# A change to a kernel

A Trainium2 kernel in raw Bass. Each change is traced through the code before it is run; then its result is given, and at the end why.

## The inputs

From the reference program:

~~~python
D_MODEL = 1024
BATCH = 1
SEQ = 1024
DEPTH = 1
N_MIXERS = 2
N_HGRN = (DEPTH + N_MIXERS - 1) // N_MIXERS
N_CONV = DEPTH // N_MIXERS
HGRN_EXPAND = 128
HGRN_HEADS = D_MODEL // HGRN_EXPAND
HGRN_DK = HGRN_EXPAND
HGRN_FDIM = HGRN_HEADS * HGRN_DK
HGRN_DV = D_MODEL // HGRN_HEADS
HGRN_CHUNK = 64
CONV_WIDTH = 31
FFN_CONV_WIDTH = 3
D_FF = 2816
N_MOD = 6
EPS = 1e-6
kernel_name = "hybrid_hgrn2_conformer_convffn_adaln"
_drawn_inputs = setup_inputs
def setup_inputs(seed: int = 0) -> dict:
    key = jax.random.key(seed)
    ks = jax.random.split(key, 24)
    D, F = D_MODEL, D_FF
    nrm = lambda k, shape, s: jax.random.normal(k, shape, jnp.float32) * s
    return {
        "x": nrm(ks[0], (BATCH, SEQ, D), 1.0),
        "c": nrm(ks[1], (BATCH, D), 1.0),
        "ada_w": nrm(ks[2], (DEPTH, D, N_MOD * D), 0.5 * D ** -0.5),
        "ada_b": nrm(ks[3], (DEPTH, N_MOD * D), 0.02),
        "pre_mix_g": 1.0 + nrm(ks[4], (DEPTH, D), 0.02),
        "post_mix_g": 1.0 + nrm(ks[5], (DEPTH, D), 0.02),
        "pre_ffn_g": 1.0 + nrm(ks[6], (DEPTH, D), 0.02),
        "post_ffn_g": 1.0 + nrm(ks[7], (DEPTH, D), 0.02),
        "hgrn_w_in": nrm(ks[8], (N_HGRN, D, 2 * HGRN_FDIM + 2 * D), D ** -0.5),
        "hgrn_lb_logits": nrm(ks[9], (DEPTH + 1, HGRN_FDIM), 1.0),
        "hgrn_gnorm_g": 1.0 + nrm(ks[10], (N_HGRN, HGRN_DV), 0.02),
        "hgrn_w_out": nrm(ks[11], (N_HGRN, D, D), D ** -0.5),
        "conv_w_in": nrm(ks[12], (N_CONV, D, 2 * D), D ** -0.5),
        "conv_b_in": nrm(ks[13], (N_CONV, 2 * D), 0.02),
        "conv_dw_w": nrm(ks[14], (N_CONV, CONV_WIDTH, D), CONV_WIDTH ** -0.5),
        "conv_dw_b": nrm(ks[15], (N_CONV, D), 0.02),
        "conv_ln_g": 1.0 + nrm(ks[16], (N_CONV, D), 0.02),
        "conv_ln_b": nrm(ks[17], (N_CONV, D), 0.02),
        "conv_w_out": nrm(ks[18], (N_CONV, D, D), D ** -0.5),
        "conv_b_out": nrm(ks[19], (N_CONV, D), 0.02),
        "ffn_w_up": nrm(ks[20], (DEPTH, D, 2 * F), D ** -0.5),
        "ffn_dw_w": nrm(ks[21], (DEPTH, FFN_CONV_WIDTH, 2 * F), FFN_CONV_WIDTH ** -0.5),
        "ffn_dw_b": nrm(ks[22], (DEPTH, 2 * F), 0.02),
        "ffn_w_down": nrm(ks[23], (DEPTH, F, D), F ** -0.5),
    }
def setup_inputs(seed=0):
    import zlib
    import numpy as np
    out = dict(_drawn_inputs(seed))
    spreads = {}
    factors = {'pre_mix_g': 7.453,
     'post_mix_g': 8.0,
     'pre_ffn_g': 20.739,
     'post_ffn_g': 34.09,
     'hgrn_gnorm_g': 8.0,
     'ffn_dw_b': 21.505}
    for name, (base, spread) in spreads.items():
        noise = np.random.default_rng([zlib.crc32(name.encode()), seed]).standard_normal(out[name].shape)
        drawn = base * np.exp(spread * noise) if base else spread * noise
        out[name] = __import__('jax').numpy.asarray(drawn.astype(out[name].dtype))
    for name, factor in factors.items():
        out[name] = (out[name] * factor).astype(out[name].dtype)
    return out
~~~

## The kernel

This version passes the check below. Parts that the changes do not touch are left out, as marked.

~~~python
from contextlib import ExitStack
import concourse.bass as bass
from concourse import mybir
ALU = mybir.AluOpType
ACT = mybir.ActivationFunctionType
F32 = mybir.dt.float32
F32R = mybir.dt.float32r
I32 = mybir.dt.int32
AX_X = mybir.AxisListType.X
P = 128
EPS = 1e-6
BANK = 512
class Tally:
    def __init__(self):
        self.base, self.n = 0, 0
# ... lines 16 to 19 left out
    def now(self):
        return self.base + self.n
    def restart(self, base):
        self.base, self.n = base, 0
def hybrid_layer(nc, x, c, ada_w, ada_b, pre_mix_g, post_mix_g, pre_ffn_g, post_ffn_g,
                 w_in, lb_logits, gnorm_g, w_out, w_up, dw_w, dw_b, w_down, out):
    T, D = x.shape[1], x.shape[2]
    NT = T // P
    KD = D // P
    H = KD
    F = w_down.shape[1]
    FT = F // P
    TH = T // BANK
    LEVELS = 7
    AC = BANK
    JH = KD // 2
    START_PIECES = 2 * D // AC
    PIECES = 6 * D // AC - START_PIECES
    CP = AC // P
    assert T == 1024 and D == 1024 and FT * P == F and NT == 8 and TH == 2 and PIECES == H
    x_rows = x.rearrange("b (n p) d -> (b n) p d", p=P)
    out_rows = out.rearrange("b (n p) d -> (b n) p d", p=P)
# ... lines 42 to 45 left out
    w_down_rows = w_down.rearrange("l (k p) n -> (l k) p n", p=P)
    Q_COL, F_COL, I_COL, G_COL = 0, D, 2 * D, 3 * D
    x1_rows = nc.dram_tensor("x_after_mixer", (NT, P, D), F32, kind="Internal").ap()
    ctx = ExitStack()
    with ctx:
        def sb(name, shape, dt=F32, where=None):
            return (where or ctx).enter_context(nc.sbuf_tensor(name, shape, dt))
        def sem(name):
            return ctx.enter_context(nc.semaphore(name))
# ... lines 55 to 57 left out
        minus_half = sb("minus_half", [P, 8])
# ... lines 59 to 68 left out
        tiny = sb("tiny", [P, 8, 8])
        stat = sb("stat", [P, 8, 8])
        mod_rows = sb("mod_rows", [P, 4, D])
# ... lines 72 to 99 left out
        START_COLS = [v * D + r * AC for r in range(2) for v in range(2)]
# ... lines 101 to 105 left out
        h_f32 = [q_dec[:, 0:BANK], q_dec[:, BANK:T],
# ... lines 107 to 109 left out
        slabs = sb("slabs", [P, 3, D], F32, project)
        WO_EARLY = 5
        wo_early = sb("wo_early", [P, WO_EARLY, 2, D], F32R, project)
        o_split = sb("o_split", [P, 2, 2, KD // 2, P], F32R, project)
        wo_late = sb("wo_late", [P, KD - WO_EARLY, 2, D], F32R, project)
        norm_tile = slabs[:, 0, :]
        def wo_split(k, part):
            return wo_early[:, k, part, :] if k < WO_EARLY else wo_late[:, k - WO_EARLY, part, :]
        project.close()
        mixer.close()
        up = ExitStack()
        up_split = sb("up_split", [P, 2, 2, KD, P], F32R, up)
        up_raw = sb("up_raw", [P, 2, KD, P], F32, up)
        act = sb("act", [P, FT, T], F32, up)
        conv_a, conv_b, sig_a = mod_rows[:, 0, :], mod_rows[:, 1, :], mod_rows[:, 2, :]
        up.close()
        early.close()
        down = ExitStack()
# ... lines 128 to 137 stand in the diff
        UNITS = [(r * (KD // 2) + n, half) for r in range(2) for half in range(2) for n in range(KD // 2)]
        UNIT_BANK = [4, 5, 6, 2, 3] + [4 + u % 3 for u in range(NT + KD - 5)]
        UNIT_BEFORE = [max([v for v in range(u) if UNIT_BANK[v] == UNIT_BANK[u]], default=None)
                       for u in range(NT + KD)]
        vec_in = sem("vec_in")
        dw_in = sem("dw_in")
        x_in = [sem(f"x_in{i}") for i in range(NT)]
        w_in_arrived = [sem(f"w_in_arrived{s}") for s in range(2)]
        start_in = [sem(f"start_in{m}") for m in range(2 * START_PIECES)]
        ada_in = [sem(f"ada_in{s}") for s in range(2)]
        post_in = sem("post_in")
        wo_in = [sem(f"wo_in{s}") for s in range(2)]
        xt_in = [sem(f"xt_in{u}") for u in range(2)]
# ... lines 151 to 158 stand in the diff
        dve_own = sem("dve_own")
        vecs_turned = sem("vecs_turned")
        dw_turned = sem("dw_turned")
        vecs_copied = sem("vecs_copied")
        lb_shifted = sem("lb_shifted")
        lb_exp = sem("lb_exp")
        c_sig = sem("c_sig")
        x_squared = sem("x_squared")
        x_mean = sem("x_mean")
        x_normed = sem("x_normed")
        x_turned = sem("x_turned")
        h_scaled = sem("h_scaled")
        h_split = sem("h_split")
        cond_made = sem("cond_made")
        start_summed = sem("start_summed")
        start_rowed = sem("start_rowed")
        start_copied = sem("start_copied")
        start_turned = sem("start_turned")
# ... lines 177 to 213 left out
        x1_mean = sem("x1_mean")
        x1_normed = sem("x1_normed")
        x1_turned = sem("x1_turned")
        h2_scaled = sem("h2_scaled")
        h2_split = sem("h2_split")
        up_hi = [sem(f"up_hi{s}") for s in range(2)]
        up_lo = [sem(f"up_lo{s}") for s in range(2)]
        upped = [sem(f"upped{s}") for s in range(2)]
        tap0 = [sem(f"tap0{s}") for s in range(2)]
        conved = [sem(f"conved{s}") for s in range(2)]
        a_sig = sem("a_sig")
        gated = sem("gated")
        a_hi = sem("a_hi")
        a_lo = sem("a_lo")
        wd_hi = sem("wd_hi")
        wd_lo = sem("wd_lo")
        downed = sem("downed")
# ... lines 231 to 236 stand in the diff
        block = ctx.enter_context(nc.Block())
        @block.sync
        def _(sp):
            for i, rows in enumerate((c, pre_mix_g, pre_ffn_g)):
                sp.dma_start(vec_rows[i * KD:(i + 1) * KD, :],
                             rows.rearrange("a (k p) -> (a k) p", p=P)).then_inc(vec_in, 16)
            sp.dma_start(vec_rows[3 * KD:5 * KD, :],
                         lb_logits.rearrange("a (k p) -> (a k) p", p=P)).then_inc(vec_in, 16)
            sp.dma_start(vec_rows[5 * KD:7 * KD, :],
                         ada_b[:, 0:2 * D].rearrange("a (k p) -> (a k) p", p=P)).then_inc(vec_in, 16)
            sp.dma_start(vec_rows[7 * KD:VR, :], gnorm_g).then_inc(vec_in, 16)
            sp.dma_start(dw_rows[:, 0:3, :], dw_w.rearrange("a t (n p) -> n (a t) p", p=P)).then_inc(dw_in, 16)
            sp.dma_start(dw_rows[:, 3, :], dw_b.rearrange("a (n p) -> (a n) p", p=P)).then_inc(dw_in, 16)
            def load_w(n, col):
                sp.dma_start(w_raw[:, n % 2, :, :], w_in_cols[:, :, col]).then_inc(w_in_arrived[n % 2], 16)
            def load_piece(p):
                for s in range(2):
# ... lines 254 to 280 left out
            with sp.Fori(0, H - 1) as h:
# ... lines 282 to 292 left out
            for k in range(KD):
# ... lines 294 to 296 left out
                if k == 1:
                    sp.dma_start(slabs[:, 0, :], post_mix_g.broadcast_to((P, D))).then_inc(post_in, 16)
                if k == 3:
                    sp.wait_ge(mods_made, 1)
                    sp.dma_start(slabs[:, 0, :], post_ffn_g.broadcast_to((P, D))).then_inc(post_in, 16)
            sp.wait_ge(wo_lo, KD)
            sp.dma_start(slabs[:, 1, :], x_rows[0]).then_inc(xt_in[0], 16)
            sp.dma_start(slabs[:, 2, :], x_rows[1]).then_inc(xt_in[1], 16)
            with sp.Fori(0, NT // 2 - 1) as ii:
                for u in range(2):
                    sp.wait_ge(x1_made, 2 * ii + u + 1)
                    sp.dma_start(x1_rows[2 * ii + u], mod_rows[:, 1 + u, :]).then_inc(x1_stored[u], 16)
                    sp.dma_start(slabs[:, 1 + u, :], x_rows[2 * ii + u + 2]).then_inc(xt_in[u], 16)
            sp.wait_ge(o_lo[1], NT)
            sp.dma_start(up_raw[:, 0, :, :], w_up_cols[:, :, 0:P]).then_inc(up_in[0], 16)
            sp.dma_start(up_raw[:, 1, :, :], w_up_cols[:, :, F:F + P]).then_inc(up_in[1], 16)
            for u in range(2):
                sp.wait_ge(x1_made, NT - 1 + u)
                sp.dma_start(x1_rows[NT - 2 + u], mod_rows[:, 1 + u, :]).then_inc(x1_stored[u], 16)
            with sp.Fori(0, FT - 1) as j:
                for s in range(2):
                    sp.wait_ge(up_lo[s], j + 1)
                    sp.dma_start(up_raw[:, s, :, :],
                                 w_up_cols[:, :, bass.ds(s * F + P + j * P, P)]).then_inc(up_in[s], 16)
# ... lines 321 to 329 stand in the diff
                    sp.dma_start(wd_raw[:, s, :], w_down_rows[4 * m + s, :, 0:BANK]).then_inc(wd_in[s], 16)
            for s in range(2):
                sp.wait_ge(wd_lo, FT + s - 5)
                sp.dma_start(wd_raw[:, s, :], w_down_rows[FT - 2 + s, :, 0:BANK]).then_inc(wd_in[s], 16)
# ... lines 334 to 350 stand in the diff
            pool.memset(ident[:, :], 0.0).then_inc(pool_own, own.up())
            pool.memset(level_mask[:, :, :], 1.0).then_inc(pool_own, own.up())
            pool.memset(ones[:, :], 1.0).then_inc(consts_made, 1)
            pool.memset(minus_half[:, :], -0.5).then_inc(consts_made, 1)
            pool.wait_ge(pool_own, own.now)
            pool.affine_select(out=ident[:, :], in_=ident[:, :], compare_op=ALU.not_equal, fill=1.0, base=0,
                               pattern=[[-1, P]], channel_multiplier=1).then_inc(consts_made, 1)
            for j in range(LEVELS):
                half = 1 << j
                m = level_mask[:, j, :].rearrange("p (n w) -> p n w", w=half)
                blocks = P // (2 * half)
                pool.affine_select(out=m, in_=m, compare_op=ALU.is_ge, fill=0.0, base=0,
                                   pattern=[[-2 * half, blocks], [0, half]],
                                   channel_multiplier=1).then_inc(pool_own, own.up())
                pool.wait_ge(pool_own, own.now)
                pool.affine_select(out=m, in_=m, compare_op=ALU.is_ge, fill=0.0, base=half - 1,
                                   pattern=[[2 * half, blocks], [0, half]],
                                   channel_multiplier=-1).then_inc(consts_made, 1)
            pool.memset(scores[:, :], 0.0).then_inc(consts_made, 1)
            pool.wait_ge(consts_made, 2)
            for r in range(2):
                some = slice(r * (NT // 2), (r + 1) * (NT // 2))
                pool.wait_ge(x_mean, r + 1)
                pool.tensor_tensor(stat[:, 0, some], tiny[:, 0, some], minus_half[:, 0:NT // 2],
                                   ALU.pow).then_inc(rooted, 1)
            with pool.Fori(0, H) as h:
                pool.wait_ge(o_mean, h + 1)
                pool.tensor_tensor(stat[:, 1, :], tiny[:, 1, :], minus_half[:, :], ALU.pow).then_inc(rooted, 1)
            with pool.Fori(0, NT) as i:
                pool.wait_ge(y_mean, i + 1)
                pool.tensor_tensor(stat[:, 2, 0:1], tiny[:, 2, 0:1], minus_half[:, 0:1],
                                   ALU.pow).then_inc(rooted, 1)
# ... lines 383 to 391 stand in the diff
            for i in range(NT):
                sa.wait_ge(x_in[i], 16)
                if i > 0:
                    sa.wait_ge(x_squared, i)
                sa.activation(pair(0), x_sb[:, i, :], ACT.Square,
                              accum_out=tiny[:, 5, i:i + 1]).then_inc(x_squared, 1)
                if i == 1:
                    sa.wait_ge(lb_shifted, 1)
                    sa.activation(stat[:, 5:7, :], stat[:, 5:7, :], ACT.Exp).then_inc(lb_exp, 1)
                    sa.activation(cond[:, :], vec_cols[:, 0:KD], ACT.Sigmoid).then_inc(c_sig, 1)
            def split_w(n, s, load):
                sa.wait_ge(w_in_arrived[s], 16 * load)
                if not isinstance(n, int) or n >= 2:
                    sa.wait_ge(projected, n - 1)
                sa.activation(w_split[:, s, 0, :, :], w_raw[:, s, :, :], ACT.Copy).then_inc(w_hi, 1)
            def ada_row(p, dst):
                sa.wait_ge(ada_spread, p + 1)
                sa.activation(mod_flat[:, bass.ts(dst, AC)], ps[:, 6, :], ACT.Copy).then_inc(ada_rowed, 1)
            def copy_start(p):
                sa.wait_ge(start_rowed, p + 1)
                sa.activation(start_row, ps[0:1, 7, :], ACT.Copy).then_inc(start_copied, 1)
# ... lines 413 to 415 left out
            for u, (k, half) in enumerate(UNITS):
# ... lines 417 to 421 left out
                for dst in (h_f32[u % 4], hT[:, 0, k, 0:BANK])[:2 - half]:
                    last = sa.activation(dst, ps[:, UNIT_BANK[u], :], ACT.Identity, bias=mix_shift[:, k:k + 1],
# ... lines 424 to 452 left out
            def head_square(h):
                sa.wait_ge(o_ready, h + 1)
                sa.activation(tok[:, :, :].rearrange("p n d -> p (n d)"), pair(3), ACT.Square).then_inc(o_squared, 1)
            sigmoid_f(0)
            split_w(2, 0, 2)
            with sa.Fori(0, H - 1) as h:
# ... lines 459 to 489 left out
            def square_y(i, u):
                sa.wait_ge(o_used[1], i + 1)
                sa.activation(pair(3), pair(u), ACT.Square, accum_out=tiny[:, 6, 0:1]).then_inc(y_squared, 1)
# ... lines 493 to 498 left out
            def norm_x1(i, u):
                sa.wait_ge(x1_made, i + 1)
                sa.activation(pair(3), mod_rows[:, 1 + u, :], ACT.Square,
                              accum_out=tiny[:, 7, 0:1]).then_inc(x1_squared, 1)
# ... lines 503 to 505 left out
                sa.activation(norm_tile, mod_rows[:, 1 + u, :], ACT.Copy,
                              scale=stat[:, 3, 0:1]).then_inc(x1_normed, 1)
# ... lines 508 to 526 left out
            with sa.Fori(1, NT // 2 - 1) as ii:
# ... lines 528 to 552 left out
            for u in range(2):
                sa.wait_ge(x1_stored[u], 16 * NT // 2)
            first_tap(0, 0, conv_a)
            split_up(1, 0)
            sigmoid_a(0)
            first_tap(0, 1, conv_b)
            split_up(1, 1)
            with sa.Fori(1, FT - 1) as j:
                first_tap(j, 0, conv_a)
                split_up(j + 1, 0)
                sigmoid_a(j)
                first_tap(j, 1, conv_b)
                split_up(j + 1, 1)
            first_tap(FT - 1, 0, conv_a)
            sigmoid_a(FT - 1)
            def split_down(kk, k, r, load, freed=lambda kk: kk - 1):
                s = r % 2
                if freed:
                    sa.wait_ge(downed, freed(kk))
                sa.activation(a_split[:, s, 0, :], act[:, k, :], ACT.Copy).then_inc(a_hi, 1)
                sa.wait_ge(wd_in[r], 16 * load)
# ... lines 574 to 580 stand in the diff
            split_down(0, 0, 0, 1, None)
            split_down(1, 1, 1, 1, None)
            first_tap(FT - 1, 1, conv_b)
            split_down(2, 2, 2, 1)
            split_down(3, 3, 3, 1)
            with sa.Fori(1, FT // 4) as m:
                for r in range(4):
                    split_down(4 * m + r, 4 * m + r, r, m + 1)
            sa.wait_ge(gated, FT)
            split_down(FT - 2, FT - 2, 0, FT // 4 + 1)
            split_down(FT - 1, FT - 1, 1, FT // 4 + 1)
            split_down(FT, 0, 2, FT // 4 + 1)
            for t in range(NT):
                square_out(0, t)
            split_down(FT + 1, 1, 3, FT // 4 + 1, None)
            with sa.Fori(0, FT // 4) as m:
                for r in range(4):
# ... lines 598 to 605 stand in the diff
            own = Tally()
            def link(ins):
                ins.then_inc(dve_own, own.up())
                ve.wait_ge(dve_own, own.now)
            ve.wait_ge(vecs_turned, 1)
            ve.tensor_copy(vec_cols[:, :], ps[:, 4, 0:VR]).then_inc(vecs_copied, 1)
            ve.wait_ge(vecs_copied, 1)
            l0, l1 = vec_cols[:, 3 * KD:4 * KD], vec_cols[:, 4 * KD:5 * KD]
            e0, e1 = stat[:, 5, :], stat[:, 6, :]
            link(ve.tensor_tensor(stat[:, 7, :], l0, l1, ALU.max))
            ve.tensor_tensor(e0, l0, stat[:, 7, :], ALU.subtract)
            ve.tensor_tensor(e1, l1, stat[:, 7, :], ALU.subtract).then_inc(lb_shifted, 1)
            ve.wait_ge(dw_turned, 1)
            ve.tensor_copy(dw_cols[:, :, :].rearrange("p t n -> p (t n)"), ps[:, 5, 0:8 * FT]).then_inc(vecs_copied, 1)
            ve.wait_ge(lb_exp, 1)
            link(ve.tensor_tensor(stat[:, 7, :], e0, e1, ALU.add))
            link(ve.reciprocal(stat[:, 7, :], stat[:, 7, :]))
            link(ve.tensor_tensor(low[:, :], e0, stat[:, 7, :], ALU.mult))
            ve.tensor_scalar(high[:, :], low[:, :], -1.0, 1.0, ALU.mult, ALU.add)
            ve.wait_ge(c_sig, 1)
            ve.tensor_tensor(cond[:, :], cond[:, :], vec_cols[:, 0:KD], ALU.mult).then_inc(cond_made, 1)
            ve.wait_ge(cond_made, 1)
            for r in range(2):
                some = slice(r * (NT // 2), (r + 1) * (NT // 2))
                ve.wait_ge(x_squared, (r + 1) * (NT // 2))
                ve.tensor_scalar(tiny[:, 0, some], tiny[:, 5, some], 1.0 / D, EPS,
                                 ALU.mult, ALU.add).then_inc(x_mean, 1)
                ve.wait_ge(rooted, r + 1)
                for i in range(r * (NT // 2), (r + 1) * (NT // 2)):
                    ve.tensor_scalar(x_sb[:, i, :], x_sb[:, i, :], stat[:, 0, i:i + 1], None,
                                     ALU.mult).then_inc(x_normed, 1)
# ... lines 637 to 640 left out
            def ada_piece(p):
                acc = ada_acc[:, :]
                for s in range(2):
                    ve.wait_ge(ada_in[s], 16 * (s + 1) * (p + 1))
                    for j in range(JH):
                        k = s * JH + j
                        if k == 0:
                            if not isinstance(p, int) or p > 0:
                                ve.wait_ge(ada_spread, p)
                            ins = ve.tensor_scalar(acc, ada_raw[:, s, j, :], cond[:, k:k + 1], None, ALU.mult)
                        else:
                            ins = ve.scalar_tensor_tensor(out=acc, in0=ada_raw[:, s, j, :], scalar=cond[:, k:k + 1],
                                                          in1=acc, op0=ALU.mult, op1=ALU.add)
                        if j == JH - 1:
                            ins.then_inc(ada_used, 1)
                            ve.wait_ge(ada_used, 2 * p + s + 1)
                        else:
                            link(ins)
                ve.tensor_tensor(ada_acc[0:1, :], ada_acc[0:1, :], ada_bias[:, :], ALU.add).then_inc(ada_summed, 1)
            def start_piece(p):
# ... lines 661 to 664 left out
                for j in range(JH):
                    src = ada_slot[2 * p % len(ada_slot)][:, j, :]
                    if j == 0:
                        ins = ve.tensor_scalar(acc, src, cond[:, j:j + 1], None, ALU.mult)
                    else:
                        ins = ve.scalar_tensor_tensor(out=acc, in0=src, scalar=cond[:, j:j + 1],
                                                      in1=acc, op0=ALU.mult, op1=ALU.add)
                    if j < JH - 1:
                        link(ins)
                ins.then_inc(start_summed, 1)
            def start_mod(p):
# ... lines 676 to 679 left out
                if p % 2 == 0:
                    ve.tensor_tensor(mix_shift[:, some], ps[:, 7, 0:CP], bias, ALU.add).then_inc(mix_made, 1)
                else:
                    link(ve.scalar_tensor_tensor(out=mix_scale[:, some], in0=ps[:, 7, 0:CP], scalar=1.0, in1=bias,
                                                 op0=ALU.add, op1=ALU.add))
                    ve.tensor_tensor(mix_scale[:, some], mix_scale[:, some],
                                     vec_cols[:, KD:2 * KD][:, some], ALU.mult).then_inc(mix_made, 1)
            def modulation(shift, scale, gain):
                ve.tensor_copy(shift[:, :], ps[:, 7, 0:KD])
                return ve.scalar_tensor_tensor(out=scale[:, :], in0=ps[:, 7, KD:2 * KD], scalar=1.0, in1=gain,
                                               op0=ALU.add, op1=ALU.mult)
            def split_units(first, end):
                for u in range(first, end):
                    k, half = UNITS[u]
                    hi, lo = (hT[:, part, k, half * BANK:(half + 1) * BANK] for part in range(2))
                    ve.wait_ge(h_scaled, u + 1)
                    if half == 1:
                        link(ve.tensor_copy(hi, h_f32[u % 4]))
# ... lines 698 to 711 left out
            def forget(h):
                ve.wait_ge(sig_done, 3 * h + 1)
                ve.tensor_scalar(f_dec[:, :], gate[:, :], high[:, bass.ds(h, 1)], low[:, bass.ds(h, 1)],
                                 ALU.mult, ALU.add).then_inc(sig_used, 1)
            def mask(n, bank_n):
# ... lines 717 to 722 left out
                ve.copy_predicated(
                    scores[:, :].rearrange("p (n two w) -> p n two w", two=2, w=half)[:, :, 1, :],
                    level_mask[:, n - 1, :].bitcast(I32).unsqueeze(1).broadcast_to((P, NT, P // 2)),
                    ps[:, bank_n, :].rearrange("p (n w) -> p n w", w=half)).then_inc(masked, 1)
# ... lines 727 to 730 left out
            def take_level(h, n):
                j = n - 1
                half = 1 << j
                tj = total(j).rearrange("p (n two) -> p n two", two=2)
                blocks = T // (2 * half)
                right = q_dec[:, :].rearrange("p (n two w) -> p n two w", two=2, w=half)[:, :, 1, :]
                left = k_dec[:, :].rearrange("p (n two w) -> p n two w", two=2, w=half)[:, :, 0, :]
# ... lines 738 to 741 left out
                ve.tensor_tensor(total(j + 1).unsqueeze(2), tj[:, :, 0:1], tj[:, :, 1:2], ALU.mult)
# ... lines 743 to 745 left out
                ve.tensor_tensor(right, right, tj[:, :, 0:1].broadcast_to((P, blocks, half)), ALU.mult)
                ve.tensor_tensor(left, left, tj[:, :, 1:2].broadcast_to((P, blocks, half)),
                                 ALU.mult).then_inc(decayed, 1)
                mask(n, level_bank[n])
            level_bank = [None, 6, 7, 4, 5, 4, 5, 4]
            def head_start(h):
                ve.wait_ge(sig_used, 3 * h + 1)
                ve.tensor_scalar(k_dec[:, :], f_dec[:, :], -1.0, 1.0, ALU.mult, ALU.add)
                ve.wait_ge(sig_done, 3 * h + 2)
                ve.tensor_tensor(q_act[:, :], pair(1), gate[:, :], ALU.mult).then_inc(sig_used, 1)
                ve.wait_ge(sig_used, 3 * h + 2)
                ve.tensor_tensor(q_dec[:, :], q_act[:, :], f_dec[:, :], ALU.mult).then_inc(decayed, 1)
# ... lines 758 to 760 left out
            def gate_out(h):
                ve.wait_ge(sig_done, 3 * h + 3)
                ve.tensor_tensor(g_act[:, :], pair(1), gate[:, :], ALU.mult).then_inc(sig_used, 1)
            def head_states(h):
# ... lines 765 to 767 left out
                link(ve.tensor_copy(states[:, 0, :], kv[:, 0, :]))
                for ch in range(1, NT - 1):
                    ins = ve.scalar_tensor_tensor(out=states[:, ch, :], in0=states[:, ch - 1, :],
                                                  scalar=tot[:, ch:ch + 1], in1=kv[:, ch, :],
                                                  op0=ALU.mult, op1=ALU.add)
                    if ch < NT - 2:
                        link(ins)
                ins.then_inc(states_ready, 1)
            def head_norm(h):
                o = pair(3).rearrange("p (c d) -> p c d", d=P)
                ve.wait_ge(o_squared, h + 1)
                link(ve.reduce_sum(tiny[:, 2, :], tok[:, :, :], axis=AX_X))
                ve.tensor_scalar(tiny[:, 1, :], tiny[:, 2, :], 1.0 / P, EPS, ALU.mult, ALU.add).then_inc(o_mean, 1)
                ve.wait_ge(rooted, h + 3)
                ve.tensor_tensor(tok[:, :, :], o, stat[:, 1, :].unsqueeze(2).broadcast_to((P, NT, P)),
                                 ALU.mult).then_inc(o_normed, 1)
            def head_end(h):
                ve.wait_ge(o_turned, h + 1)
# ... lines 786 to 794 stand in the diff
                head_start(h)
                split_w(4 * h + 4, 0)
                for n in range(3, LEVELS + 1):
                    take_level(h, n)
                gate_out(h)
                split_w(4 * h + 5, 1)
                head_states(h)
                forget(h + 1)
                head_norm(h)
                split_w(4 * h + 6, 0)
                head_end(h)
                ve.wait_ge(ada_summed, h + 1)
                ada_piece(h + 1)
                assert own.n == per
            own.restart(base + (H - 1) * per)
            last = H - 1
            def split_wo(k):
                ve.wait_ge(wo_hi, k + 1)
# ... lines 813 to 820 left out
            for n in range(3, LEVELS + 1):
# ... lines 822 to 824 left out
                if n == 5:
                    ve.wait_ge(post_in, 16)
                    ve.tensor_tensor(mod_rows[:, 0, :], mod_rows[:, 0, :], slabs[:, 0, :],
                                     ALU.mult).then_inc(mods_made, 1)
# ... lines 829 to 841 left out
            ve.tensor_tensor(mod_rows[:, 3, :], mod_rows[:, 3, :], slabs[:, 0, :], ALU.mult).then_inc(mods_made, 1)
            head_end(last)
            def make_x1(i, u, times):
                x1 = mod_rows[:, 1 + u, :]
                ve.wait_ge(y_squared, i + 1)
                ve.tensor_scalar(tiny[:, 2, 0:1], tiny[:, 6, 0:1], 1.0 / D, EPS,
                                 ALU.mult, ALU.add).then_inc(y_mean, 1)
                if not isinstance(times, int) or times > 0:
                    ve.wait_ge(x1_stored[u], 16 * times)
                ve.wait_ge(rooted, 2 + H + 2 * i + 1)
                link(ve.scalar_tensor_tensor(out=x1, in0=pair(u), scalar=stat[:, 2, 0:1], in1=mod_rows[:, 0, :],
                                             op0=ALU.mult, op1=ALU.mult))
                ve.wait_ge(xt_in[u], 16 * (times + 1))
                ve.tensor_tensor(x1, x1, slabs[:, 1 + u, :], ALU.add).then_inc(x1_made, 1)
            def mean_x1(i):
                ve.wait_ge(x1_squared, i + 1)
                ve.tensor_scalar(tiny[:, 3, 0:1], tiny[:, 7, 0:1], 1.0 / D, EPS,
                                 ALU.mult, ALU.add).then_inc(x1_mean, 1)
            def split_h2(i):
# ... lines 861 to 863 left out
                link(ve.tensor_copy(hi, h2))
# ... lines 865 to 880 left out
            base, per = own.now, 4
            with ve.Fori(1, NT // 2 - 1) as ii:
                own.restart(base + (ii - 1) * per)
# ... lines 884 to 886 left out
            own.restart(base + (NT // 2 - 2) * per)
# ... lines 888 to 898 left out
            def more_taps(j, s, dst):
                ft = j + s * FT
                ve.wait_ge(tap0[s], j + 1)
                link(ve.scalar_tensor_tensor(out=dst[:, 1:T], in0=pair(s)[:, 0:T - 1],
                                             scalar=dw_cols[:, 1, bass.ds(ft, 1)], in1=dst[:, 1:T],
                                             op0=ALU.mult, op1=ALU.add))
                ve.scalar_tensor_tensor(out=dst[:, 2:T], in0=pair(s)[:, 0:T - 2],
                                        scalar=dw_cols[:, 0, bass.ds(ft, 1)], in1=dst[:, 2:T],
                                        op0=ALU.mult, op1=ALU.add).then_inc(conved[s], 1)
            def gate_ffn(j):
                ve.wait_ge(conved[1], j + 1)
                link(ve.tensor_tensor(conv_b, conv_b, conv_a, ALU.mult))
                ve.wait_ge(a_sig, j + 1)
                ve.tensor_tensor(act[:, j, :], conv_b, sig_a, ALU.mult).then_inc(gated, 1)
            base, per = own.now, 3
            with ve.Fori(0, FT - 1) as j:
                own.restart(base + j * per)
# ... lines 916 to 921 left out
            own.restart(base + (FT - 1) * per)
            more_taps(FT - 1, 0, conv_a)
            def split_down(kk, k, r):
                s = r % 2
                ve.wait_ge(a_hi, kk + 1)
                ve.tensor_tensor(a_split[:, s, 1, :], act[:, k, :], a_split[:, s, 0, :].bitcast(F32),
                                 ALU.subtract).then_inc(a_lo, 1)
                ve.wait_ge(wd_hi, kk + 1)
                ve.tensor_tensor(wd_split[:, s, 1, :], wd_raw[:, r, :], wd_split[:, s, 0, :].bitcast(F32),
                                 ALU.subtract).then_inc(wd_lo, 1)
            split_down(0, 0, 0)
            split_down(1, 1, 1)
            more_taps(FT - 1, 1, conv_b)
            gate_ffn(FT - 1)
            split_down(2, 2, 2)
            split_down(3, 3, 3)
            with ve.Fori(1, FT // 4) as m:
                for r in range(4):
                    split_down(4 * m + r, 4 * m + r, r)
            split_down(FT - 2, FT - 2, 0)
            split_down(FT - 1, FT - 1, 1)
            split_down(FT, 0, 2)
# ... lines 944 to 971 stand in the diff
            PARTS = ((HI, HI), (HI, LO), (LO, HI))
            def turn(dst, src, n=P):
                return pe.transpose(dst, src, ident[0:n, 0:n])
            pe.wait_ge(consts_made, 3 + LEVELS + 1)
            pe.wait_ge(vec_in, 16 * 6)
            turn(ps[:, 4, 0:VR], vec_rows, VR).then_inc(vecs_turned, 1)
            pe.wait_ge(dw_in, 32)
            for t in range(4):
                last = turn(ps[:, 5, 2 * FT * t:2 * FT * (t + 1)], dw_rows[:, t, :], 2 * FT)
            last.then_inc(dw_turned, 1)
            def spread(p):
                pe.wait_ge(ada_summed, p + 1)
                if not isinstance(p, int) or p > 0:
                    pe.wait_ge(ada_rowed, p)
                pe.matmul(ps[:, 6, :], ones[:, :], ada_acc[:, :], start=True, stop=True).then_inc(ada_spread, 1)
            def turn_mods(row):
                for v in range(2):
                    for k in range(KD):
                        last = turn(ps[:, 7, v * KD + k:v * KD + k + 1],
                                    mod_rows[0:1, row + v, k * P:(k + 1) * P], 1)
                last.then_inc(mod_turned, 1)
            def project_tile(s, half, k):
                for n, (a, b) in enumerate(PARTS):
                    last = pe.matmul(ps[:, 2 * s + half, :], w_split[:, s, a, k, :],
                                     hT[:, b, k, half * BANK:(half + 1) * BANK],
# ... lines 997 to 1016 left out
            def level(h, n, bank_n, masked_n=None):
# ... lines 1018 to 1021 left out
                for ch in range(NT):
                    moving = chunk(q_dec, ch).rearrange("p (n two w) -> p n two w", two=2, w=half)[:, :, 1, :]
                    last = pe.matmul(ps[:, bank_n, ch * (P // 2):(ch + 1) * (P // 2)], chunk(k_dec, ch), moving,
# ... lines 1025 to 1059 left out
            def turn_unit(u):
# ... lines 1061 to 1064 left out
                for n in range(NT // 2):
                    last = turn(ps[:, UNIT_BANK[u], n * P:(n + 1) * P],
                                x_sb[:, half * (NT // 2) + n, k * P:(k + 1) * P])
                last.then_inc(x_turned, 1)
            def start_piece(p):
                m = 2 * p + 1
                row = ps[0:1, 7, :]
# ... lines 1072 to 1079 left out
            def turn_start(p):
                pe.wait_ge(start_copied, p + 1)
                for tile in range(CP):
                    last = turn(ps[:, 7, tile:tile + 1], start_row[:, tile * P:(tile + 1) * P], 1)
# ... lines 1084 to 1096 left out
            pe.matmul(ps[:, 7, :], ones[:, :], x_sb[:, 0, 0:BANK], start=True, stop=True)
# ... lines 1098 to 1149 left out
            with pe.Fori(0, H - 1) as h:
# ... lines 1151 to 1174 left out
            def mix_out(i, u, q, first=False):
                pe.wait_ge(o_lo[q], i + 1)
                for kq in range(KD // 2):
# ... lines 1178 to 1180 left out
                    for half in range(2):
                        for n, (a, b) in enumerate(PARTS):
                            last = pe.matmul(ps[:, 2 * u + half, :], o_split[:, q, a, kq, :],
                                             wo_split(k, b)[:, half * BANK:(half + 1) * BANK],
# ... lines 1185 to 1197 left out
            with pe.Fori(0, NT // 2 - 1) as ii:
# ... lines 1199 to 1204 left out
            def up_half(s, half, done=None):
                for k in range(KD):
                    for n, (a, b) in enumerate(PARTS):
                        last = pe.matmul(ps[:, 2 * s + half, :], up_split[:, s, a, k, :],
                                         hT[:, b, k, half * BANK:(half + 1) * BANK],
# ... lines 1210 to 1223 left out
            with pe.Fori(1, FT) as j:
# ... lines 1225 to 1229 left out
            def down_tile(s, t, start, stop):
                for n, (a, b) in enumerate(PARTS):
                    last = pe.matmul(ps[:, t, :], a_split[:, s, a, t * P:(t + 1) * P], wd_split[:, s, b, :],
                                     start=(start and n == 0), stop=(stop and n == 2))
                return last
            def down_step(kk, s):
                pe.wait_ge(wd_lo, kk + 1)
                for t in range(NT):
                    last = down_tile(s, t, False, False)
                last.then_inc(downed, 1)
            def down_half(half):
                base = half * FT
                pe.wait_ge(wd_lo, base + 1)
                for t in range(NT):
                    if half == 1:
                        pe.wait_ge(left_kept, t + 1)
                    elif t in (0, 2):
                        pe.wait_ge(conved[t // 2], FT)
                    last = down_tile(0, t, True, False)
                last.then_inc(downed, 1)
                down_step(base + 1, 1)
# ... lines 1251 to 1261 stand in the diff
_INS = ["x", "c", "ada_w", "ada_b", "pre_mix_g", "post_mix_g", "pre_ffn_g", "post_ffn_g", "hgrn_w_in",
        "hgrn_lb_logits", "hgrn_gnorm_g", "hgrn_w_out", "ffn_w_up", "ffn_dw_w", "ffn_dw_b", "ffn_w_down"]
def kernel(**inputs):
    import numpy as _np
    import concourse.bacc as _bacc
    from concourse import mybir as _mybir
    from concourse.bass_utils import run_bass_kernel_spmd as _run
    nc = _bacc.Bacc("TRN2", target_bir_lowering=False, num_devices=1)
    arrays, args = {}, []
    for name in _INS:
        a = _np.ascontiguousarray(inputs[name])
        arrays[f"in_{name}"] = a
        args.append(nc.dram_tensor(f"in_{name}", a.shape, _mybir.dt.from_np(a.dtype), kind="ExternalInput").ap())
    shape = arrays["in_x"].shape
    args.append(nc.dram_tensor("out_x", shape, _mybir.dt.from_np(_np.dtype("float32")), kind="ExternalOutput").ap())
    hybrid_layer(nc, *args)
    r = _run(nc, [arrays], core_ids=[0])
    return r.results[0]["out_x"]
~~~

## The check

Each version is built for the chip and then run in the instruction-level simulator with its race detector on. The run must end, and the outputs must be finite and agree with the reference within bounds. A version can fail by a data race, a semaphore race, a deadlock, NaN or inf, wrong values, a read of memory that it has not written, or a refusal by the build. The simulator fills memory that was never written with NaN and refuses most reads of bytes that still belong to an earlier tile.

## Change 1, to the kernel above

~~~diff
--- before.py
+++ after.py
@@ -128,10 +128,10 @@
         a_split = sb("a_split", [P, 2, 2, T], F32R, down)
         wd_split = sb("wd_split", [P, 2, 2, BANK], F32R, down)
         wd_raw = sb("wd_raw", [P, 4, BANK], F32, down)
-        y_left = sb("y_left", [P, NT, BANK], F32, down)
-        x1_in = sb("x1_in", [P, 2, D], F32, down)
-        out_sb = sb("out_sb", [P, 2, D], F32, down)
+        y_gained = sb("y_gained", [P, NT, D], F32, down)
         down.close()
+        out_sb = act[:, 0:NT, :]
+        squares = act[:, NT:NT + NT // 2, :].rearrange("p n (two d) -> p (n two) d", two=2)
         ps = ctx.enter_context(nc.psum_tensor("ps", [P, 8, BANK], F32))
         def pair(n):
             return ps[:, 2 * n:2 * n + 2, :].rearrange("p a b -> p (a b)")
@@ -151,8 +151,8 @@
         x1_stored = [sem(f"x1_stored{u}") for u in range(2)]
         up_in = [sem(f"up_in{s}") for s in range(2)]
         wd_in = [sem(f"wd_in{s}") for s in range(4)]
-        x1_back = [sem(f"x1_back{u}") for u in range(2)]
-        out_stored = [sem(f"out_stored{u}") for u in range(2)]
+        x1_back = [sem(f"x1_back{t}") for t in range(NT)]
+        out_stored = sem("out_stored")
         pool_own = sem("pool_own")
         consts_made = sem("consts_made")
         rooted = sem("rooted")
@@ -231,6 +231,8 @@
         y_bank = sem("y_bank")
         out_squared = sem("out_squared")
         left_kept = sem("left_kept")
+        right_kept = sem("right_kept")
+        left_mean = sem("left_mean")
         out_mean = sem("out_mean")
         out_rooted = sem("out_rooted")
         out_made = sem("out_made")
@@ -321,9 +323,6 @@
             sp.wait_ge(upped[1], FT)
             for kk in range(4):
                 sp.dma_start(wd_raw[:, kk, :], w_down_rows[kk, :, 0:BANK]).then_inc(wd_in[kk], 16)
-            for u in range(2):
-                sp.wait_ge(x1_stored[u], 16 * NT // 2)
-                sp.dma_start(x1_in[:, u, :], x1_rows[u]).then_inc(x1_back[u], 16)
             with sp.Fori(1, FT // 4) as m:
                 for s in range(4):
                     sp.wait_ge(wd_lo, 4 * m + s - 3)
@@ -334,17 +333,24 @@
             for s in range(2):
                 sp.wait_ge(wd_lo, FT + s - 3)
                 sp.dma_start(wd_raw[:, 2 + s, :], w_down_rows[s, :, BANK:D]).then_inc(wd_in[2 + s], 16)
-            with sp.Fori(0, FT // 4) as m:
+            def load_right(m, s):
+                sp.wait_ge(wd_lo, FT + 4 * m + s - 1)
+                sp.dma_start(wd_raw[:, s, :], w_down_rows[4 * m + s + 2, :, BANK:D]).then_inc(wd_in[s], 16)
+            with sp.Fori(0, FT // 4 - 2) as m:
                 for s in range(4):
-                    sp.wait_ge(wd_lo, FT + 4 * m + s - 1)
-                    sp.dma_start(wd_raw[:, s, :], w_down_rows[4 * m + s + 2, :, BANK:D]).then_inc(wd_in[s], 16)
+                    load_right(m, s)
+            for u in range(2):
+                sp.wait_ge(x1_stored[u], 16 * NT // 2)
+            for m in range(2):
+                for s in range(4):
+                    load_right(FT // 4 - 2 + m, s)
+                    t = 4 * m + s
+                    sp.wait_ge(a_lo, FT + t + 1)
+                    sp.dma_start(out_sb[:, t, :], x1_rows[t]).then_inc(x1_back[t], 16)
             for t in range(NT):
                 sp.wait_ge(out_made, t + 1)
-                sp.dma_start(out_rows[t], out_sb[:, t % 2, :]).then_inc(out_stored[t % 2], 16)
-                if t + 2 < NT:
-                    sp.dma_start(x1_in[:, t % 2, :], x1_rows[t + 2]).then_inc(x1_back[t % 2], 16)
-            for u in range(2):
-                sp.wait_ge(out_stored[u], 16 * NT // 2)
+                sp.dma_start(out_rows[t], out_sb[:, t, :]).then_inc(out_stored, 16)
+            sp.wait_ge(out_stored, 16 * NT)
         @block.gpsimd
         def _(pool):
             own = Tally()
@@ -383,9 +389,9 @@
                 pool.wait_ge(x1_mean, i + 1)
                 pool.tensor_tensor(stat[:, 3, 0:1], tiny[:, 3, 0:1], minus_half[:, 0:1],
                                    ALU.pow).then_inc(rooted, 1)
-            for t in range(0, NT, 2):
-                pool.wait_ge(out_mean, t // 2 + 1)
-                pool.tensor_tensor(stat[:, 4, t:t + 2], tiny[:, 4, t:t + 2], minus_half[:, 0:2],
+            for t in range(NT):
+                pool.wait_ge(out_mean, t + 1)
+                pool.tensor_tensor(stat[:, 4, t:t + 1], tiny[:, 4, t:t + 1], minus_half[:, 0:1],
                                    ALU.pow).then_inc(out_rooted, 1)
         @block.scalar
         def _(sa):
@@ -574,7 +580,7 @@
                 sa.activation(wd_split[:, s, 0, :], wd_raw[:, r, :], ACT.Copy).then_inc(wd_hi, 1)
             def square_out(half, t):
                 sa.wait_ge(y_bank, half * NT + t + 1)
-                sa.activation(y_left[:, t, :] if half == 0 else out_sb[:, t % 2, 0:BANK], ps[:, t, :], ACT.Square,
+                sa.activation(y_gained[:, t, 0:BANK] if half == 0 else squares[:, t, :], ps[:, t, :], ACT.Square,
                               accum_out=tiny[:, half, t:t + 1]).then_inc(out_squared, 1)
             sa.wait_ge(upped[1], FT)
             sa.wait_ge(gated, 2)
@@ -598,8 +604,6 @@
                     split_down(FT + 2 + 4 * m + r, 4 * m + r + 2, r, m + (FT // 4 + 2),
                                lambda kk: kk - 2)
             for t in range(NT):
-                if t >= 2:
-                    sa.wait_ge(out_stored[t % 2], 16 * (t // 2))
                 square_out(1, t)
         @block.vector
         def _(ve):
@@ -786,9 +790,9 @@
                 ve.wait_ge(sig_used, 3 * h + 3)
                 ve.scalar_tensor_tensor(out=oT[:, h, :], in0=pair(2), scalar=vec_cols[:, 7 * KD:VR],
                                         in1=g_act[:, :], op0=ALU.mult, op1=ALU.mult).then_inc(head_out, 1)
+            ada_piece(0)
             forget(0)
             split_w(2, 0)
-            ada_piece(0)
             base, per = own.now, (NT - 2) + 1 + 2 * (JH - 1)
             with ve.Fori(0, H - 1) as h:
                 own.restart(base + h * per)
@@ -944,28 +948,27 @@
             g2 = mod_rows[:, 3, :]
             for t in range(NT):
                 ve.wait_ge(out_squared, t + 1)
-                ve.tensor_tensor(y_left[:, t, :], ps[:, t, :], g2[:, 0:BANK], ALU.mult).then_inc(left_kept, 1)
+                ve.tensor_tensor(y_gained[:, t, 0:BANK], ps[:, t, :], g2[:, 0:BANK], ALU.mult).then_inc(left_kept, 1)
             split_down(FT + 1, 1, 3)
+            ve.tensor_scalar(tiny[:, 5, :], tiny[:, 0, :], 1.0 / D, EPS, ALU.mult, ALU.add).then_inc(left_mean, 1)
             with ve.Fori(0, FT // 4) as m:
                 for r in range(4):
                     split_down(FT + 2 + 4 * m + r, 4 * m + r + 2, r)
             def finish(t):
-                o, x1 = out_sb[:, t % 2, :], x1_in[:, t % 2, :]
-                ve.wait_ge(out_rooted, t // 2 + 1)
-                ve.wait_ge(x1_back[t % 2], 16 * (t // 2 + 1))
-                ve.scalar_tensor_tensor(out=o[:, 0:BANK], in0=y_left[:, t, :], scalar=stat[:, 4, t:t + 1],
-                                        in1=x1[:, 0:BANK], op0=ALU.mult, op1=ALU.add)
-                ve.scalar_tensor_tensor(out=o[:, BANK:D], in0=o[:, BANK:D], scalar=stat[:, 4, t:t + 1],
-                                        in1=x1[:, BANK:D], op0=ALU.mult, op1=ALU.add).then_inc(out_made, 1)
-            for t in range(0, NT, 2):
-                for u in range(2):
-                    ve.wait_ge(out_squared, NT + t + u + 1)
-                    ve.tensor_tensor(out_sb[:, u, BANK:D], ps[:, t + u, :], g2[:, BANK:D], ALU.mult)
-                link(ve.tensor_tensor(tiny[:, 5, t:t + 2], tiny[:, 0, t:t + 2], tiny[:, 1, t:t + 2], ALU.add))
-                ve.tensor_scalar(tiny[:, 4, t:t + 2], tiny[:, 5, t:t + 2], 1.0 / D, EPS,
-                                 ALU.mult, ALU.add).then_inc(out_mean, 1)
-                for u in range(2):
-                    finish(t + u)
+                ve.wait_ge(right_kept, t + 1)
+                ve.wait_ge(out_rooted, t + 1)
+                ve.wait_ge(x1_back[t], 16)
+                ve.scalar_tensor_tensor(out=out_sb[:, t, :], in0=y_gained[:, t, :], scalar=stat[:, 4, t:t + 1],
+                                        in1=out_sb[:, t, :], op0=ALU.mult, op1=ALU.add).then_inc(out_made, 1)
+            ve.wait_ge(left_mean, 1)
+            for t in range(NT):
+                ve.wait_ge(out_squared, NT + t + 1)
+                ve.tensor_tensor(y_gained[:, t, BANK:D], ps[:, t, :], g2[:, BANK:D], ALU.mult).then_inc(right_kept, 1)
+                ve.scalar_tensor_tensor(out=tiny[:, 4, t:t + 1], in0=tiny[:, 1, t:t + 1], scalar=1.0 / D,
+                                        in1=tiny[:, 5, t:t + 1], op0=ALU.mult, op1=ALU.add).then_inc(out_mean, 1)
+                if t > 0:
+                    finish(t - 1)
+            finish(NT - 1)
         @block.tensor
         def _(pe):
             HI, LO = 0, 1
@@ -1251,11 +1254,12 @@
                 with pe.Fori(1, FT // 2 - 1) as kk:
                     for s in range(2):
                         down_step(base + 2 * kk + s, s)
+                if half == 0:
+                    down_step(base + FT - 2, 0)
                 pe.wait_ge(wd_lo, base + FT)
                 for t in range(NT):
-                    last = down_tile(0, t, False, False)
-                    if t == NT - 1:
-                        last.then_inc(downed, 1)
+                    if half == 1:
+                        down_tile(0, t, False, False)
                     down_tile(1, t, False, True).then_inc(y_bank, 1)
             down_half(0)
             down_half(1)
~~~

### Trace

1. The diff, hunk by hunk.
- `y_left`, `x1_in` and `out_sb` become `y_gained` [P, 8, 1024]. `out_sb` now views act rows 0-7, and `squares` views rows 8-11.
- `x1_back` becomes 8 semaphores and `out_stored` one. `right_kept` and `left_mean` are new.
- SP: the early x1 loads go. `load_right` runs 3 trips in a loop, then 2 unrolled trips interleaved with x1 loads. Then come eight stores and one wait.
- GpSimd: one root per `t`.
- ScalarE: new scratch targets in `square_out`, and the `out_stored` waits are dropped.
- VectorE: `ada_piece(0)` moves before `forget(0)`; the tail is new.
- TensorE: step FT-2 of half 0 becomes a `down_step`. In half 1 the last `downed` increment is dropped.

2. Space and placement. The old trio took 16384 + 8192 + 8192 = 32768 bytes per partition, and `y_gained` takes 8*1024*4 = 32768, so growth is zero. The `down` stack is 16384 + 8192 + 8192 + 32768 = 65536. Could its tail now reach act too early? `up_split` and `up_raw` take 24576 before act. The old `x1_in`, ending at 57344, was loaded while act was live, so `early` holds at least 32 KiB. `hT` is read as [2, 8, 1024] four-byte elements, 65536 bytes, and is live under `up`. With `up` at 114688 bytes and `mod_rows` at 16384 the sum is 196608 of about 212992. Only about 16 KiB remains, so a 32 KiB `early` must include `hT`. Then `down` lies inside `early`, clear of act. Its first writes follow `upped[1]` at FT, and `y_gained` is first written after `y_bank`, later still.

3. Views. `act[:, 8:12, :]` rearranged to (n two) d has strides 1024 and 512, which merge into 8 rows of 512. The scalar output is 512 fp32 elements, matching the bank. Legal.

4. x1 loads into act rows. The lines are `sp.wait_ge(a_lo, FT + t + 1)` and `sp.dma_start(out_sb[:, t, :], x1_rows[t])`. With FT = 22, the half 1 call kk = 22 + t reads row k = t: `split_down(FT, 0, 2)`, `split_down(FT + 1, 1, 3)`, then FT+2+4m+r with row 4m+r+2. For t = 0 the wait is 23, raised by the VectorE subtract of kk = 22, the last VectorE reader of row 0. The ScalarE read of the same row came before `ve.wait_ge(a_hi, kk + 1)`. For t = 7 the wait is 30, raised by kk = 29, which reads row 7. Half 0 reads are all earlier on those queues.

5. SP order and deadlock. Trips m = 0..2 wait for wd_lo 21..32. Unrolled m = 3 waits for 33..36, interleaved with a_lo 23..26. m = 4 waits for 37..40, interleaved with a_lo 27..30. Each a_lo value is already reached when the preceding wd_lo wait passes, so no added wait holds back a weight load. Rows loaded run from 2 to 4*4+3+2 = 21, the same set as before. The `x1_stored` waits for 64 moved but still precede every x1 reload, so the DRAM read is covered.

6. `downed` accounting. Half 0 gives: step 0, step 1, steps 2..19 by `pe.Fori(1, FT // 2 - 1)`, then `down_step(base + FT - 2, 0)`, a total of 21. Does any step run twice or drop out? In half 0 the final loop runs only `down_tile(1, ...)`, step 21. In half 1 it runs both slots, steps 42 and 43. Each step runs once.
- kk = 22 waits for 21: step 20 has left slot 0.
- kk = 23 has no wait, but ScalarE has passed `square_out(0, 7)`, which waits for y_bank 8, after step 21.
- kk = 24 waits for 22, i.e. step 22. kk = 43 waits for 41, and half 1 supplies 20 increments, steps 22..41, ending at 41. The removed 42nd increment has no printed waiter.

7. PSUM. `square_out(1, t)` waits for y_bank 8+t+1, raised by the last matmul to bank t. VectorE reads the bank after `out_squared` 8+t+1. TensorE's half 1 start on bank t still waits for `left_kept` t+1. So no two engines share a bank.

8. `squares` writes. Rows 8-11 are last read by VectorE at kk = 30..33. The writes come after y_bank 9, which needs `pe.wait_ge(wd_lo, base + FT)` = 44. wd_lo 44 comes from a later instruction on the VectorE queue, which is strict FIFO. Covered.

9. Left half. ScalarE writes squares into `y_gained[:, t, 0:BANK]`. VectorE overwrites that only after `out_squared` t+1. The row sum lands in `tiny[:, 0, t]`.

10. Mean. `left_mean` computes tiny5 = tiny0/D + EPS after out_squared reached 8. The tail computes tiny4 = tiny1/D + tiny5, so EPS enters once and the value equals the old formula. `ve.wait_ge(left_mean, 1)` closes the same-engine read of tiny5. This matters because the Trainium skill's VectorE page warns that the DRAIN does not protect such a read. GpSimd reads column t after out_mean t+1 while VectorE writes column t+1: disjoint bytes.

11. `finish(t)`. Right half: `right_kept` t+1. Root: `out_rooted` t+1. x1: `x1_back[t]` at 16, the full count of its only DMA. The left half was written by VectorE long before, and the waits on the later `left_mean` and `right_kept` follow it. Output and in1 are the same access pattern, so the in-place form is element-aligned. The value is y*g2*r + x1 across all 1024 columns. For t = 0 `finish` is delayed to trip 1, and `finish(NT - 1)` closes t = 7. GpSimd needs only out_mean, so no cycle exists.

12. Stores. SP stores after out_made t+1, and no one rewrites the rows. `sp.wait_ge(out_stored, 128)` asks for all eight full counts, so sharing one semaphore gives no intermediate wait to fool.

13. `ada_piece(0)` earlier. Its link count is unchanged, and `base` is taken after all three calls, so `assert own.n == per` is untouched. Could it wait on something that `forget(0)` or `split_w(2, 0)` releases? It needs `ada_in[0]` at 16 and `ada_in[1]` at 32 (16*(s+1)). The gates of SP's piece 0 loads are in left-out lines. Nor are the placements of `ada_raw` and `ada_acc` shown. In the steady loop `ada_piece(h + 1)` runs with the next head's `f_dec` already live, so those buffers do not share bytes with it. No printed line makes a cycle.

14. Weighing. No fault is shown. The riskiest new access is the x1 DMA into act, closed by `sp.wait_ge(a_lo, FT + t + 1)`. The residual doubt is the moved `ada_piece(0)`, whose feeding loads are unseen. The forecast is that the run should end with correct values.

Verdict before the run: it passes the check (chance of passing: 83 in 100).

### Result

The version passed the check.

## Why change 1 passed

A near version failed with a data race:

~~~text
PsumBankConflict: PSUM bank conflict (core 0): Activation READ(ps) and the earlier DVE READ(ps) both use PSUM bank 0, partitions 0-31, and nothing orders them: the earlier instruction is DVE instruction #880 and engine Activation is only synchronized with DVE instructions through #879.
Prior Instruction I-2070 : DVE TensorTensor wait:S[y_bank]>=9 out=[dt.float32@y_gained_set+512:[[8192, 128], [1, 512]]] in=[dt.float32@ps_set:[[4096, 128], [1, 512]], dt.float32@mod_rows_set+3584:[[4096, 128], [1, 512]]] op=AluOpType.mult  update:S[right_kept]++1
[cut]
~~~

From that version to this one:

~~~diff
--- before.py
+++ after.py
@@ -963,7 +963,6 @@
             ve.wait_ge(left_mean, 1)
             for t in range(NT):
-                ve.wait_ge(y_bank, NT + t + 1)
+                ve.wait_ge(out_squared, NT + t + 1)
                 ve.tensor_tensor(y_gained[:, t, BANK:D], ps[:, t, :], g2[:, BANK:D], ALU.mult).then_inc(right_kept, 1)
-                ve.wait_ge(out_squared, NT + t + 1)
                 ve.scalar_tensor_tensor(out=tiny[:, 4, t:t + 1], in0=tiny[:, 1, t:t + 1], scalar=1.0 / D,
                                         in1=tiny[:, 5, t:t + 1], op0=ALU.mult, op1=ALU.add).then_inc(out_mean, 1)
~~~

The easiest place to break is the right half in VectorE's tail. For each `t`, ScalarE's `square_out(1, t)` waits for `y_bank` 8 + t + 1 and reads `ps[:, t, :]`. VectorE then reads the same bank to write `y_gained[:, t, BANK:D]`. Its guard is `ve.wait_ge(out_squared, NT + t + 1)`, placed ahead of that `tensor_tensor`. ScalarE raises this count on completing the square, so the two reads are ordered.

The near version guarded the multiply with `ve.wait_ge(y_bank, NT + t + 1)` and waited for `out_squared` only afterwards. At t = 0 both engines were released by `y_bank` at 9. The message shows this: DVE I-2070 with `wait:S[y_bank]>=9` and an Activation read both use bank 0, with Activation synchronized only through DVE #879 while the multiply is #880.

Neither instruction writes the bank. The deciding rule is that two engines may not be in one PSUM bank and quadrant unordered, reads included. The message enforces it, and the Trainium skill's PSUM page states it, with wrong data measured for ScalarE-read against VectorE-read on trn2.

The other new overlaps are held by `sp.wait_ge(a_lo, FT + t + 1)` before x1 lands in act row t, and by `pe.wait_ge(wd_lo, base + FT)` at 44 before `squares` is written over rows 8 to 11.

The trace in hindsight. The forecast was right. Step 7 decided it, naming the `out_squared` wait ahead of VectorE's read of bank t, the order that the near version lacked: it had the same wait, but after the read. Step 14 ranked the x1 load into act as the riskiest access instead; that is a ranking, and steps 4 and 5 close it with correct counts. The recount agrees: 21 `downed` increments in half 0, 20 in half 1, 41 needed by kk = 43. Step 2 infers that `early` includes `hT`, and step 13 rests on left-out loads and placements for `ada_piece(0)`. The pass settles both doubts for the simulator only; a chip run was not run.

To carry over. When a tail is reordered so that two engines each read the same PSUM bank and quadrant, check that the later reader's read is ordered after the earlier reader's completion, for example by a wait on its semaphore, since a shared wait on the producing matmul leaves the two reads unordered.
